# A change to a kernel

A Trainium2 kernel in Tile. Each change is traced through the code before it is run; then its result is given, and at the end why.

## The inputs

From the reference program:

~~~python
D_MODEL = 1024
BATCH = 1
SEQ = 2048
DEPTH = 1
N_Q_HEADS = 8
N_KV_HEADS = 2
HEAD_DIM = 64
WINDOW = 128
ATTN_BLOCK = WINDOW
ROPE_THETA = 10000.0
MLSTM_HEADS = 4
MLSTM_HEAD_DIM = 128
MLSTM_CHUNK = 64
CONV_WIDTH = 4
D_FF = -(-8 * D_MODEL // (3 * 256)) * 256
NORM_EPS = 1e-6
ATTN_Q_WIDTH = N_Q_HEADS * HEAD_DIM
ATTN_KV_WIDTH = N_KV_HEADS * HEAD_DIM
MLSTM_WIDTH = MLSTM_HEADS * MLSTM_HEAD_DIM
IN_SPLIT_SIZES = (ATTN_Q_WIDTH, ATTN_KV_WIDTH, ATTN_KV_WIDTH,
                  MLSTM_WIDTH, MLSTM_WIDTH, MLSTM_WIDTH, MLSTM_WIDTH,
                  MLSTM_HEADS, MLSTM_HEADS, D_MODEL, D_MODEL)
IN_WIDTH = sum(IN_SPLIT_SIZES)
kernel_name = 'hybrid_swa_sink_mlstm_gated_block'
~~~

The reference program's inputs, by name, type and shape:

~~~text
x: float32 [1, 2048, 1024]
c: float32 [1, 1024]
positions: int32 [1, 2048]
w_ada: float32 [1, 1024, 6144]
b_ada: float32 [1, 6144]
g_pre_mix: float32 [1, 1024]
g_post_mix: float32 [1, 1024]
w_in: float32 [1, 1024, 4872]
b_if: float32 [1, 8]
conv_w: float32 [1, 4, 1024]
conv_b: float32 [1, 1024]
attn_sinks: float32 [1, 8]
mlstm_norm_w: float32 [1, 512]
w_branch_attn: float32 [1, 512, 1024]
w_branch_mlstm: float32 [1, 512, 1024]
w_out: float32 [1, 1024, 1024]
g_pre_ffn: float32 [1, 1024]
g_post_ffn: float32 [1, 1024]
w_ffn_gate: float32 [1, 1024, 2816]
w_ffn_up: float32 [1, 1024, 2816]
w_ffn_down: float32 [1, 2816, 1024]
~~~

## The kernel

This version passes the check below. Parts that the changes do not touch are left out, as marked.

~~~python
import math
from contextlib import ExitStack
import numpy as np
import concourse.bass as bass
import concourse.tile as tile
from concourse import mybir
from concourse.masks import make_identity
F32 = mybir.dt.float32
F32R = mybir.dt.float32r
I32 = mybir.dt.int32
U32 = mybir.dt.uint32
AF = mybir.ActivationFunctionType
ALU = mybir.AluOpType
AX = mybir.AxisListType
PSUM = bass.MemoryType.PSUM
P = 128
S = 2048
D = 1024
KD = D // P
TB = 512
NT = TB // P
NBLK = S // TB
FF = 2816
NFF = FF // P
HQ, HKV, HD = 8, 2, 64
GQ = HQ // HKV
MH, MD = 4, 128
EPS = 1e-6
NEG = -1.0e30
L_X, L_HT = 9000.0, 1400.0
L_ROPE, L_ROPEK, L_QK, L_ATT2 = 5000.0, 3000.0, 1500.0, 7000.0
L_GATE, L_SCAN = 3500.0, 6000.0
L_SOFT, L_PT, L_PV = 8000.0, 1300.0, 2000.0
L_ML, L_KW, L_OUT, L_STATE = 2500.0, 2000.0, 1500.0, 1500.0
L_S, L_LN = 1800.0, 5000.0
ADA = [(0, 512, (0, 1)), (512, 256, ()), (768, 256, ())]
ADA_AHEAD = (1, 2, 3)
C_Q, C_K, C_QM, C_KM, C_VM, C_OM, C_IF, C_GA, C_GM = 0, 512, 768, 1280, 1792, 2304, 2816, 2824, 3848
PI = math.pi
def _parts(value, bits):
    out, rest = [], value
    for b in bits:
        if b is None:
            out.append(float(np.float32(rest)))
            break
        e = math.floor(math.log2(abs(rest))) if rest else 0
        q = 2.0 ** (e - b + 1)
        part = math.floor(rest / q) * q
        out.append(part)
        rest -= part
    return out
def decoder_block(ctx: ExitStack, tc: tile.TileContext, a: dict, out: bass.AP, dbg=None):
    nc = tc.nc
    V, A, G, T = nc.vector, nc.scalar, nc.gpsimd, nc.tensor
    x_d = a["x"][0]
    w_in = a["w_in"][0]
    const = ctx.enter_context(tc.tile_pool(name="const", bufs=1))
    wpool = ctx.enter_context(tc.tile_pool(name="wpool", bufs=2))
    hpool = ctx.enter_context(tc.tile_pool(name="hpool", bufs=1))
    small = ctx.enter_context(tc.tile_pool(name="small", bufs=2))
    tpool = ctx.enter_context(tc.tile_pool(name="tpool", bufs=1))
    ps_acc = ctx.enter_context(tc.tile_pool(name="ps_acc", bufs=4, space=PSUM))
    ps_mix = ctx.enter_context(tc.tile_pool(name="ps_mix", bufs=4, space=PSUM))
    p1 = ExitStack()
    mpool = p1.enter_context(tc.tile_pool(name="mpool", bufs=1))
    bpool = p1.enter_context(tc.tile_pool(name="bpool", bufs=9))
    kvp = p1.enter_context(tc.tile_pool(name="kvp", bufs=1))
    uid = [0]
    def nm(s):
        uid[0] += 1
        return f"{s}{uid[0]}"
    def acc_tile():
        return ps_acc.tile([P, 512], F32, tag="acc", name=nm("acc"))
    def mix_tile():
        return ps_mix.tile([P, 512], F32, tag="mix", name=nm("mix"))
    def tx(shape, dtype=F32):
        return tpool.tile(shape, dtype, tag="tx", name=nm("tx"), bufs=6)
    def tm(shape, dtype=F32):
        return mpool.tile(shape, dtype, tag="tm", name=nm("tm"), bufs=9)
    def big(shape, dtype=F32):
        t = bpool.tile([P, 2048], dtype, tag="big", name=nm("big"))
        return t.rearrange("p (k c) -> p k c", k=shape[0])
    w_ada = a["w_ada"][0]
    def load_x(src, big, i):
        xb = big([2, D])
        nc.sync.dma_start(xb, src[i * 256:(i + 1) * 256, :].rearrange("(t p) c -> p t c", p=P))
        return xb
    def load_ada(c0, n):
        kn = 2048 // n
        raws = {0: [], 1: []}
        for k0 in range(0, KD, 4):
            for part in (0, 1):
                if k0 % kn == 0:
                    raws[part].append(big([kn, n]))
                nc.sync.dma_start(raws[part][-1][:, k0 % kn:k0 % kn + 4, :],
                                  w_ada[:, part * D + c0:part * D + c0 + n].rearrange("(p k) c -> p k c", k=KD)[:, k0:k0 + 4, :])
        return {part: [raws[part][k // kn][:, k % kn, :] for k in range(KD)] for part in (0, 1)}
# ... lines 98 to 114 left out
    c_sb = const.tile([P, KD], F32, name="c_sb")
    nc.sync.dma_start(c_sb, a["c"].rearrange("o (p k) -> (o p) k", k=KD))
    b_if = const.tile([P, 8], F32, name="b_if")
    nc.sync.dma_start(b_if, a["b_if"].to_broadcast([P, 8]))
    sinks = const.tile([P, HQ], F32, name="sinks")
    nc.sync.dma_start(sinks, a["attn_sinks"].to_broadcast([P, HQ]))
    ada_raws = {c0: load_ada(c0, n) for c0, n, _ in ADA[:ADA_AHEAD[0]]}
    ident = const.tile([P, P], F32, name="ident")
    make_identity(nc, ident)
    ones = const.tile([P, P], F32, name="ones")
    V.memset(ones, 1.0)
    m_prev = const.tile([P, P], F32, name="m_prev")
    G.affine_select(out=m_prev, in_=ones, pattern=[[1, P]], compare_op=ALU.is_gt, fill=0.0, base=0, channel_multiplier=-1)
    mt_cur = const.tile([P, P], F32, name="mt_cur")
    G.affine_select(out=mt_cur, in_=ones, pattern=[[1, P]], compare_op=ALU.is_ge, fill=0.0, base=0, channel_multiplier=-1)
    mt_prev = const.tile([P, P], F32, name="mt_prev")
    V.tensor_scalar(mt_prev, mt_cur, -1.0, 1.0, op0=ALU.mult, op1=ALU.add)
    cneg = const.tile([P, P], F32, name="cneg")
    V.tensor_scalar(cneg, mt_prev, NEG, None, op0=ALU.mult)
    negc = const.tile([P, P], F32, name="negc")
    G.memset(negc, NEG)
    nhalf = const.tile([P, 4], F32, name="nhalf")
    G.memset(nhalf, -0.5)
    half_pi = const.tile([P, 1], F32, name="half_pi")
    G.memset(half_pi, PI / 2)
    inv_freq = const.tile([P, HD // 2], F32, name="inv_freq")
    for i in range(HD // 2):
        f = np.float32(10000.0) ** np.float32(np.float32(-2.0) * np.float32(i) / np.float32(HD))
        G.memset(inv_freq[:, i:i + 1], float(np.float32(f)))
    cols = const.tile([P, P], F32, name="cols")
    pst = mix_tile()
    T.transpose(pst[:, :P], stack, ident)
    V.tensor_copy(cols, pst[:, :P])
    def col(name, i=0, n=1):
        return cols[:, off[name] + i:off[name] + i + n]
# ... lines 150 to 153 left out
    pos = const.tile([P, S // P], F32, name="pos")
# ... lines 155 to 157 left out
    def mm(o, lhsT, rhs, start, stop):
        n = int(np.prod(rhs.shape[1:]))
        now[0] += max(110.0, n * 0.422) if rhs.dtype == F32R else max(218.0, n * 1.7)
        T.matmul(o, lhsT=lhsT, rhs=rhs, start=start, stop=stop)
    def transpose(o, i):
        now[0] += 110.0
        k = i.shape[0]
        T.transpose(o, i, ident[:k, :k])
    def spawn(gen, delay=0.0):
        st = [now[0] + delay, gen, False]
        streams.append(st)
        return st
    def step(st):
        try:
            st[0] = now[0] + next(st[1])
        except StopIteration:
            st[2] = True
            streams.remove(st)
    def tick():
        while True:
            due = [st for st in streams if st[0] <= now[0]]
            if not due:
                return
            step(min(due, key=lambda st: st[0]))
    def finish(sts):
        for st in sts:
            while not st[2]:
                now[0] = max(now[0], min(q[0] for q in streams))
                tick()
    RAWC = KD * 264
    def raw_tile(shape):
        n = int(np.prod(shape))
        t = wpool.tile([P, RAWC], F32, tag="raw", name=nm("raw"))
        return t[:, :n].rearrange("p (k c) -> p k c", k=shape[0])
    def split(src, shape, pair_heads=False, eng=V):
        n = int(np.prod(shape))
        hi = wpool.tile([P, 1024], F32R, tag="whi", name=nm("whi"))
        lo = wpool.tile([P, 1024], F32R, tag="wlo", name=nm("wlo"))
        hv = hi[:, :n].rearrange("p (k c) -> p k c", k=shape[0])
        lv = lo[:, :n].rearrange("p (k c) -> p k c", k=shape[0])
        if pair_heads:
            for k in range(shape[0]):
                sv = src[:, k, :].rearrange("p (g j d) -> p g j d", g=HKV, d=HD)
                hk, lk = (v[:, k, :].rearrange("p (j g d) -> p g j d", g=HKV, d=HD) for v in (hv, lv))
                A.copy(hk, sv)
                eng.tensor_tensor(lk, sv, hk.bitcast(F32), op=ALU.subtract)
        else:
            A.copy(hv, src)
            eng.tensor_tensor(lv, src, hv.bitcast(F32), op=ALU.subtract)
        return hv, lv
    class Raw:
        def __init__(self, load):
            self.load, self.tile, self.left = load, None, 0
    class Piece:
        def __init__(self, raw, view, shape, mms, pair_heads=False):
            self.raw, self.view, self.shape, self.mms, self.pair_heads = raw, view, shape, mms, pair_heads
            self.wt = None
            raw.left += 1
    def mm3(ps, l, r, first, last):
        mm(ps, l[0], r[0], first, False)
        mm(ps, l[0], r[1], False, False)
        mm(ps, l[1], r[0], False, last)
    def raw_cols(w, nk, c0, n):
        def load():
            t = raw_tile([nk, n])
            nc.sync.dma_start(t, w[:, c0:c0 + n].rearrange("(k p) c -> p k c", p=P))
            return t
        return Raw(load)
    def raw_rows(w, k0, nk, c0):
        def load():
            t = raw_tile([nk, 512])
            nc.sync.dma_start(t, w[k0 * P:(k0 + nk) * P, c0:c0 + 512].rearrange("(k p) c -> p k c", p=P))
            return t
        return Raw(load)
    def feature_tile(raw, view, k, i, rhs, evac):
        def mms(wt):
            ps = acc_tile()
            for kk in range(k):
                mm3(ps, (wt[0][:, kk, :], wt[1][:, kk, :]), rhs(kk), kk == 0, kk == k - 1)
                yield
            evac(i, ps)
        return Piece(raw, view, [k, P], mms)
    def feature_tiles(w, k, c0, n, rhs, evac):
        for i0 in range(0, n, 2):
            raw = raw_cols(w, k, c0 + i0 * P, 2 * P)
            for j in range(2):
                yield feature_tile(raw, lambda t, j=j: t[:, :, j * P:(j + 1) * P], k, i0 + j, rhs, evac)
    def token_group(srcs, nk, n, lhs, evac, pair_heads=False, stagger=1):
        acc = []
        srcs = list(srcs)
        held = []
        def make(si, k0, kc):
            def mms(wt):
                if not acc:
                    acc.extend(acc_tile() for _ in range(NT))
                held.append((wt, k0, kc))
                if len(srcs) - stagger <= si < len(srcs) - 1:
                    return
                for t in range(NT):
                    for w_, k0_, kc_ in held:
                        for j in range(kc_):
                            kk = k0_ + j
                            mm3(acc[t][:, :n], lhs(kk, t), (w_[0][:, j, :], w_[1][:, j, :]), kk == 0, kk == nk - 1)
                            yield
                    if si == len(srcs) - 1:
                        evac(t, acc[t])
                held.clear()
            return mms
        for si, (raw, view, k0, kc) in enumerate(srcs):
            yield Piece(raw, view, [kc, n], make(si, k0, kc), pair_heads)
    def srcs_rows(w, nk, c0):
        for k0 in range(0, nk, 4):
            kn = min(4, nk - k0)
            raw = raw_rows(w, k0, kn, c0)
            for j in range(0, kn, 2):
                yield raw, (lambda t, j=j: t[:, j:j + 2, :]), k0 + j, 2
    def run(items, between):
# ... lines 275 to 282 left out
        def advance():
            nonlocal nload, nsplit
            while True:
                alive = sum(1 for r in raws[max(0, nload - 3):nload] if r.left)
                if nload < len(raws) and alive < 2:
                    between.get(nload, lambda: None)()
                    raws[nload].tile = raws[nload].load()
                    nload += 1
                    continue
                if nsplit < len(pieces) and nsplit < done + 2 and pieces[nsplit].raw.tile is not None:
                    p = pieces[nsplit]
                    p.wt = split(p.view(p.raw.tile), p.shape, p.pair_heads, G if nsplit < 3 else V)
                    p.raw.left -= 1
                    nsplit += 1
# ... lines 297 to 308 left out
    s1 = const.tile([P, KD], F32, name="s1")
    s2 = const.tile([P, KD], F32, name="s2")
    b1 = const.tile([P, 48], F32, name="b1")
    V.tensor_scalar(b1, cols[:, off["b_ada"]:off["b_ada"] + 48], 1.0, None, op0=ALU.add)
    sh1 = const.tile([P, KD], F32, name="sh1")
    sh2 = const.tile([P, KD], F32, name="sh2")
    gg_m = mpool.tile([P, D], F32, name="gg_m")
    gg_f_d = tc.dram_tile([P, D], F32, name="gg_f_d")
    def ada_tail(acc, part, ch, kind):
        c0 = part * D + ch * 256
        ps = mix_tile()
        if kind in ("scale", "shift"):
            for j in range(2):
                mm(ps[:, j:j + 1], acc[:, j * P:(j + 1) * P], ones[:, 0:1], True, True)
            for j in range(2):
                t = ch * 2 + j
                if kind == "scale":
                    dst, g = (s1, "g_pre_mix") if part == 1 else (s2, "g_pre_ffn")
                    V.scalar_tensor_tensor(dst[:, t:t + 1], ps[:, j:j + 1], b1[:, part * 8 + t:part * 8 + t + 1],
                                           col(g, t), op0=ALU.add, op1=ALU.mult)
                else:
                    dst = sh1 if part == 0 else sh2
                    V.tensor_tensor(dst[:, t:t + 1], ps[:, j:j + 1], col("b_ada", part * 8 + t), op=ALU.add)
        else:
            g = "g_post_mix" if part == 2 else "g_post_ffn"
            gb = tx([P, 256])
            nc.sync.dma_start(gb, a[g][:, ch * 256:(ch + 1) * 256].to_broadcast([P, 256]))
            mm(ps[:, :256], ones, acc, True, True)
            if part == 2:
                V.tensor_tensor(gg_m[:, ch * 256:(ch + 1) * 256], ps[:, :256], gb, op=ALU.mult)
            else:
                V.tensor_tensor(gb, ps[:, :256], gb, op=ALU.mult)
                nc.sync.dma_start(gg_f_d[:, ch * 256:(ch + 1) * 256], gb)
    def ada_terms(acc, raw, k0, kn):
        for k in range(kn):
            c_ = c_sb[:, k0 + k:k0 + k + 1]
            if k0 + k == 0:
                V.tensor_scalar(acc, raw[:, k, :], c_, None, op0=ALU.mult)
            else:
                V.scalar_tensor_tensor(acc, raw[:, k, :], c_, acc, op0=ALU.mult, op1=ALU.add)
    def ada_first(c0, n, raws, on_pe):
# ... lines 350 to 353 left out
        for k in range(KD):
            for part in (0, 1):
                if part in on_pe:
                    mm(ps[part][0:1, :n], c_sb[:, k:k + 1], raws[part][k], k == 0, k == KD - 1)
                else:
                    ada_terms(acc[part], raws[part][k].unsqueeze(1), k, 1)
        for part in on_pe:
            A.copy(acc[part][0:1, :], ps[part][0:1, :n])
        for part in (0, 1):
            r = 1 if part in on_pe else P
            for j in range(nt):
                mm(pt[:, part * 8 + j:part * 8 + j + 1], acc[part][:r, j * P:(j + 1) * P], ones[:r, 0:1], True, True)
# ... lines 366 to 368 left out
    def ada_stream(parts, gap):
        for part, kind in parts:
            for ch in range(4):
                c0 = part * D + ch * 256
                acc = small.tile([P, 256], F32, tag="acc_ada", name=nm("acc_ada"), bufs=1)
# ... lines 374 to 385 left out
    def rsqrt_of_sumsq(ss, n):
        ms = small.tile([P, 4], F32, tag="ms", name=nm("ms"), bufs=4)
        V.tensor_scalar(ms[:, :n], ss, 1.0 / D, EPS, op0=ALU.mult, op1=ALU.add)
        r = small.tile([P, 4], F32, tag="rs", name=nm("rs"), bufs=6)
        G.tensor_tensor(r[:, :n], ms[:, :n], nhalf[:, :n], op=ALU.pow)
        return r
    H = {}
    def hprep(key, src, big, s_c, sh_c, first=False):
        hi = hpool.tile([P, KD, TB], F32R, tag="hhi", name=nm("hhi"))
        lo = hpool.tile([P, KD, TB], F32R, tag="hlo", name=nm("hlo"))
        H[key] = hi, lo
        xs = []
        xbs = x_first if first else [load_x(src, big, i) for i in range(2)]
        for i in range(2):
            xb = xbs[i]
            ss = small.tile([P, 4], F32, tag="ss", name=nm("ss"), bufs=4)
            for t in range(2):
                for hf in range(2):
                    junk = tx([P, 512])
                    A.activation(junk, xb[:, t, hf * 512:(hf + 1) * 512], AF.Square, accum_out=ss[:, 2 * hf + t:2 * hf + t + 1])
            V.tensor_tensor(ss[:, 0:2], ss[:, 0:2], ss[:, 2:4], op=ALU.add)
            r = rsqrt_of_sumsq(ss[:, 0:2], 2)
            for t in range(2):
                if first:
                    A.activation(xb[:, t, :], xb[:, t, :], AF.Copy, scale=r[:, t:t + 1])
                else:
                    V.tensor_scalar(xb[:, t, :], xb[:, t, :], r[:, t:t + 1], None, op0=ALU.mult)
                xs.append(xb[:, t, :])
        yield L_X
        for k in range(KD):
            ps = mix_tile()
            for t in range(NT):
                transpose(ps[:, t * P:(t + 1) * P], xs[t][:, k * P:(k + 1) * P])
            A.activation(hi[:, k, :], ps, AF.Identity, scale=s_c[:, k:k + 1], bias=sh_c[:, k:k + 1])
            v = tx([P, 512])
            A.activation(v, ps, AF.Identity, scale=s_c[:, k:k + 1], bias=sh_c[:, k:k + 1])
            (G if first else V).tensor_tensor(lo[:, k, :], v, hi[:, k, :].bitcast(F32), op=ALU.subtract)
            yield L_HT
    def residual_out(nk, lhs, w, keep, resid, gg, dst, stagger=1):
        st = {}
        def evac(hf, t, ps):
            if not st:
                st["ss"] = small.tile([P, 8], F32, tag="ss8", name=nm("ss8"), bufs=2)
                st["keep"] = keep([NT, 512])
            ss = st["ss"]
            junk = tx([P, 512])
            A.activation(junk, ps, AF.Square, accum_out=ss[:, hf * 4 + t:hf * 4 + t + 1])
            y = st["keep"][:, t, :] if hf == 0 else tx([P, 512])
            V.tensor_tensor(y, ps, gg[:, hf * 512:(hf + 1) * 512], op=ALU.mult)
            if hf == 0:
                return
            s = small.tile([P, 1], F32, tag="ss1", name=nm("ss1"), bufs=4)
            V.tensor_tensor(s, ss[:, t:t + 1], ss[:, 4 + t:5 + t], op=ALU.add)
            r = rsqrt_of_sumsq(s, 1)
            for h2 in range(2):
                c = slice(h2 * 512, (h2 + 1) * 512)
                xr = tx([P, 512])
                nc.sync.dma_start(xr, resid[t * P:(t + 1) * P, c])
                if h2:
                    V.scalar_tensor_tensor(xr, y, r[:, 0:1], xr, op0=ALU.mult, op1=ALU.add)
                else:
                    y0 = st["keep"][:, t, :]
                    A.activation(y0, y0, AF.Copy, scale=r[:, 0:1])
                    G.tensor_tensor(xr, y0, xr, op=ALU.add)
                nc.sync.dma_start(dst[t * P:(t + 1) * P, c], xr)
        for hf in range(2):
            yield from token_group(srcs_rows(w, nk, hf * 512), nk, 512, lhs, lambda t, ps, hf=hf: evac(hf, t, ps),
                                   stagger=stagger if hf else 1)
    x1 = [tc.dram_tile([TB, D], F32, name=f"x1_{b}") for b in range(NBLK)]
    def RE(b):
        return V
    def rope_tables(b):
        def t_():
            return tx([P, NT, 32])
        V = RE(b)
        y, t1, t2, fr = t_(), t_(), t_(), t_()
        V.tensor_tensor(y, inv_freq.unsqueeze(1).to_broadcast([P, NT, 32]),
                        pos[:, b * NT:(b + 1) * NT].unsqueeze(2).to_broadcast([P, NT, 32]), op=ALU.mult)
        MAG = 1.5 * 2.0 ** 23
        def rnd(dst, src, step, scale=None):
            if scale is None:
                V.tensor_scalar(dst, src, MAG * step, None, op0=ALU.add)
            else:
                V.tensor_scalar(dst, src, scale, MAG * step, op0=ALU.mult, op1=ALU.add)
            V.tensor_scalar(dst, dst, -MAG * step, None, op0=ALU.add)
        first = True
        for e in (20, 8):
            rnd(t1, y, 2.0 ** e)
            V.tensor_tensor(y, y, t1, op=ALU.subtract)
            turns = (2.0 ** e) / (2.0 * PI)
            f = turns - round(turns)
            fa = round(f * 4096.0) / 4096.0
            fb = round((f - fa) * 2.0 ** 24) / 2.0 ** 24
            fc = f - fa - fb
            sc = 2.0 ** -e
            rnd(t2, t1, 1.0, scale=fa * sc)
            V.scalar_tensor_tensor(t2, t1, fa * sc, t2, op0=ALU.mult, op1=ALU.subtract)
            if first:
                V.tensor_copy(fr, t2)
            else:
                V.tensor_tensor(fr, fr, t2, op=ALU.add)
            V.scalar_tensor_tensor(fr, t1, fb * sc, fr, op0=ALU.mult, op1=ALU.add)
            V.scalar_tensor_tensor(fr, t1, fc * sc, fr, op0=ALU.mult, op1=ALU.add)
            first = False
        rnd(t1, fr, 1.0)
        V.tensor_tensor(fr, fr, t1, op=ALU.subtract)
        p1, p2, p3 = _parts(2.0 * PI, (12, 12, None))
        def reduce_(z):
            rnd(t1, z, 1.0, scale=1.0 / (2.0 * PI))
            for p_ in (p1, p2, p3):
                V.scalar_tensor_tensor(z, t1, -p_, z, op0=ALU.mult, op1=ALU.add)
        reduce_(y)
        V.scalar_tensor_tensor(y, fr, 2.0 * PI, y, op0=ALU.mult, op1=ALU.add)
        reduce_(y)
        lim = float(np.nextafter(np.float32(PI), np.float32(0)))
        V.tensor_scalar(y, y, -lim, lim, op0=ALU.max, op1=ALU.min)
        V.scalar_tensor_tensor(t2, y, -1.0, y, op0=ALU.mult, op1=ALU.min)
        sin = small.tile([P, NT, 32], F32, tag="sin", name=nm("sin"), bufs=1)
        cos = small.tile([P, NT, 32], F32, tag="cos", name=nm("cos"), bufs=1)
        A.activation(sin, y, AF.Sin)
        A.activation(cos, t2, AF.Sin, bias=half_pi[:, 0:1])
        return sin, cos
    kth = kvp.tile([P, P + TB], F32R, name="kth")
    ktl = kvp.tile([P, P + TB], F32R, name="ktl")
    vat = kvp.tile([P, NT + 1, P], F32, name="vat")
    vmt = kvp.tile([P, NT, MH, MD + 1], F32, name="vmt")
    for t in range(NT):
        V.memset(vmt[:, t, :, MD:MD + 1], 1.0)
    hist = kvp.tile([P, 8, 3], F32, name="hist")
    V.memset(hist, 0.0)
    gt = kvp.tile([P, NT, 36], F32, name="gt")
    V.memset(gt, 0.0)
    rw = kvp.tile([68, TB], F32, name="rw")
    V.memset(rw, 0.0)
    mrow = kvp.tile([MH, TB + 1], F32, name="mrow")
    V.memset(mrow, 0.0)
    C = {}
    def c_tile(n):
        C[n] = kvp.tile([P, MH, MD + 1], F32, tag="cst", name=nm("cst"), bufs=3)
        return C[n]
    hp0 = hprep(0, x_d[0:TB, :], big, s1, sh1, first=True)
    next(hp0)
    tables = {0: rope_tables(0)}
    def first_h(c0, n, on_pe):
        ada_first(c0, n, ada_raws[c0], on_pe)
        for _ in range(n // P):
            next(hp0)
    w_ba = a["w_branch_attn"][0]
    w_bm = a["w_branch_mlstm"][0]
    def block(b):
        R = {}
        def lhs_h(kk, t):
            return tuple(p_[:, kk, t * P:(t + 1) * P] for p_ in H[b])
        def rhs_h(kk):
            return tuple(p_[:, kk, :] for p_ in H[b])
        def big_of(key, dtype=F32):
            if key not in R:
                R[key] = big([4, TB], dtype)
            return R[key]
        def rope(ps, heads, t):
            sin, cos = tables[b]
            W = heads * HD
            raw = tm([P, W])
            A.copy(raw, ps[:, :W])
            src = raw.rearrange("p (h u f) -> p h u f", u=2, f=32)
            cb = cos[:, t, :].unsqueeze(1).to_broadcast([P, heads * 2, 32])
            sb = sin[:, t, :].unsqueeze(1).to_broadcast([P, heads, 32])
            y = tm([P, W])
            z = tm([P, W])
            zz = z.rearrange("p (h u f) -> p h u f", u=2, f=32)
            yy = y.rearrange("p (h u f) -> p h u f", u=2, f=32)
            V.tensor_tensor(y.rearrange("p (h f) -> p h f", f=32), raw.rearrange("p (h f) -> p h f", f=32), cb, op=ALU.mult)
            V.tensor_tensor(zz[:, :, 0, :], src[:, :, 1, :], sb, op=ALU.mult)
            V.tensor_tensor(zz[:, :, 1, :], src[:, :, 0, :], sb, op=ALU.mult)
            V.tensor_tensor(yy[:, :, 0, :], yy[:, :, 0, :], zz[:, :, 0, :], op=ALU.subtract)
            V.tensor_tensor(yy[:, :, 1, :], yy[:, :, 1, :], zz[:, :, 1, :], op=ALU.add)
            return y
        def q_stream(t, y):
            yield L_ROPE
            qth, qtl = big_of("qth", F32R), big_of("qtl", F32R)
            pt = mix_tile()
            for j in range(GQ):
                transpose(pt[:, j * P:(j + 1) * P], y[:, j * P:(j + 1) * P])
            pv = pt.rearrange("p (j t) -> p j t", j=GQ)
            hi = qth[:, :, t * P:(t + 1) * P]
            A.activation(hi, pv, AF.Copy, scale=HD ** -0.5)
            V.scalar_tensor_tensor(qtl[:, :, t * P:(t + 1) * P], pv, HD ** -0.5, hi.bitcast(F32), op0=ALU.mult, op1=ALU.subtract)
        R["qk"] = []
        def evac_q(t, ps):
            R["qk"].append(spawn(q_stream(t, rope(ps, HQ, t))))
        yield from token_group(srcs_rows(w_in, KD, C_Q), KD, 512, lhs_h, evac_q, pair_heads=True)
        def carry():
            if b > 0:
                V.tensor_copy(kth[:, :P], kth[:, TB:TB + P].bitcast(F32))
                V.tensor_copy(ktl[:, :P], ktl[:, TB:TB + P].bitcast(F32))
                V.tensor_copy(vat[:, 0, :], vat[:, NT, :])
        yield carry
        def load_kv():
            raw = raw_tile([KD, 264])
            nc.sync.dma_start(raw[:, :, :256], w_in[:, C_K:C_K + 256].rearrange("(k p) c -> p k c", p=P))
            nc.sync.dma_start(raw[:, :, 256:], w_in[:, C_IF:C_IF + 8].rearrange("(k p) c -> p k c", p=P))
            return raw
        def k_stream(t, y):
            yield L_ROPEK
            pt = mix_tile()
            transpose(pt[:, :P], y)
            hi = kth[:, (t + 1) * P:(t + 2) * P]
            A.copy(hi, pt[:, :P])
            V.tensor_tensor(ktl[:, (t + 1) * P:(t + 2) * P], pt[:, :P], hi.bitcast(F32), op=ALU.subtract)
        def evac_kv(t, ps):
            V.tensor_tensor(gt[:, t, 0:4], ps[:, 256:260], b_if[:, 0:4], op=ALU.add)
            V.tensor_tensor(gt[:, t, 32:36], ps[:, 260:264], b_if[:, 4:8], op=ALU.add)
            A.copy(vat[:, t + 1, :], ps[:, 128:256])
            R["qk"].append(spawn(k_stream(t, rope(ps, HKV, t))))
        raw_kv = Raw(load_kv)
        yield from token_group([(raw_kv, (lambda r, j=j: r[:, j:j + 2, :]), j, 2) for j in range(0, KD, 2)], KD, 264, lhs_h, evac_kv)
        def gates():
            fv = gt[:, :, 32:36]
            e_, u_, d_, l_, n_ = [small.tile([P, NT, 4], F32, tag=f"sp{i}", name=nm("sp"), bufs=1) for i in range(5)]
            V.scalar_tensor_tensor(e_, fv, -1.0, fv, op0=ALU.mult, op1=ALU.min)
            A.activation(e_, e_, AF.Exp)
            V.tensor_scalar(u_, e_, 1.0, None, op0=ALU.add)
            A.activation(l_, u_, AF.Ln)
            V.tensor_scalar(d_, u_, -1.0, None, op0=ALU.add)
            V.tensor_tensor(d_, e_, d_, op=ALU.subtract)
            V.reciprocal(n_, u_)
            V.tensor_tensor(d_, d_, n_, op=ALU.mult)
            V.tensor_tensor(l_, l_, d_, op=ALU.add)
            V.scalar_tensor_tensor(fv, fv, 0.0, l_, op0=ALU.min, op1=ALU.subtract)
            yield L_GATE
            pg = mix_tile()
            for t in range(NT):
                transpose(pg[:36, t * P:(t + 1) * P], gt[:, t, :])
            lf = tm([MH, TB])
# ... lines 620 to 622 left out
            bc_ = tm([MH, TB])
            for t in range(NT):
                cs = slice(t * P, (t + 1) * P)
                V.tensor_tensor_scan(bc_[:, cs], ones[:MH, :], lf[:, cs], 0.0, op0=ALU.mult, op1=ALU.add)
            if b > 0:
                V.tensor_copy(mrow[:, 0:1], mrow[:, TB:TB + 1])
            V.tensor_tensor_scan(mrow[:, 1:], lf, ig, mrow[:, 0:1], op0=ALU.add, op1=ALU.max)
            V.tensor_tensor(rw[0:4, :], ig, bc_, op=ALU.subtract)
            V.tensor_tensor(rw[32:36, :], bc_, mrow[:, 1:], op=ALU.subtract)
            V.tensor_scalar(rw[64:68, :], mrow[:, 1:], -1.0, None, op0=ALU.mult)
            sm = small.tile([MH, 8], F32, tag="sm", name=nm("sm"), bufs=1)
            V.tensor_copy(sm[:, 0:4], mrow[:, 0:TB].rearrange("p (c t) -> p c t", t=P)[:, :, 0])
# ... lines 635 to 639 left out
            mp = small.tile([P, MH, 8], F32, tag="mp", name=nm("mp"), bufs=1)
            nc.sync.dma_start(mp, sm_d.unsqueeze(0).to_broadcast([P, MH, 8]))
            yield L_SCAN
            pc_ = mix_tile()
            for t in range(NT):
                transpose(pc_[:, t * 68:(t + 1) * 68], rw[:, t * P:(t + 1) * P])
            cl = small.tile([P, NT, 3, 4], F32, tag="cl", name=nm("cl"), bufs=1)
            pv_ = pc_[:, :NT * 68].rearrange("p (t w) -> p t w", t=NT)
            for i in range(3):
                V.tensor_copy(cl[:, :, i, :], pv_[:, :, 32 * i:32 * i + 4])
            ex = small.tile([P, 3, NT, MH], F32, tag="ex", name=nm("ex"), bufs=1)
# ... lines 651 to 656 left out
        def attention(t):
# ... lines 658 to 660 left out
            qs = slice(t * P, (t + 1) * P)
            k0 = P if first else 0
            ks = slice(t * P + k0, t * P + 2 * P)
            mx = small.tile([P, HQ], F32, tag="mx", name=nm("mx"))
            nm_ = small.tile([P, HQ], F32, tag="nmx", name=nm("nmx"))
            sums = small.tile([P, HQ], F32, tag="sums", name=nm("sums"))
            es = small.tile([P, HQ], F32, tag="es", name=nm("es"))
            banks = {}
            sc = {g: tm([P, GQ, P]) for g in range(2)}
            for jj in range(2):
                for g in range(2):
# ... lines 672 to 678 left out
                for g in range(2):
                    bv = banks[g, jj].rearrange("p (u k) -> p u k", u=2)
                    dst = sc[g][:, 2 * jj:2 * jj + 2, :]
                    A.copy(dst, bv[:, :, P:])
                    mk = m_prev.bitcast(U32).unsqueeze(1).to_broadcast([P, 2, P])
                    V.copy_predicated(dst, mk, negc.unsqueeze(1).to_broadcast([P, 2, P]) if first else bv[:, :, :P])
                if jj == 0:
                    yield 0
            for g in range(2):
                hs = slice(g * GQ, (g + 1) * GQ)
                V.tensor_reduce(mx[:, hs], sc[g], axis=AX.X, op=ALU.max)
            V.tensor_tensor(mx, mx, sinks, op=ALU.max)
            V.tensor_scalar(nm_, mx, -1.0, None, op0=ALU.mult)
            V.tensor_tensor(es, sinks, mx, op=ALU.subtract)
            A.activation(es, es, AF.Exp)
            for g in range(2):
                for j in range(GQ):
                    hd = g * GQ + j
                    A.activation(sc[g][:, j, :], sc[g][:, j, :], AF.Exp, bias=nm_[:, hd:hd + 1], accum_out=sums[:, hd:hd + 1])
                hs = slice(g * GQ, (g + 1) * GQ)
                V.tensor_tensor(sums[:, hs], sums[:, hs], es[:, hs], op=ALU.add)
                V.reciprocal(sums[:, hs], sums[:, hs])
                G.tensor_tensor(sc[g], sc[g], sums[:, hs].unsqueeze(2).to_broadcast([P, GQ, P]), op=ALU.mult)
            yield L_SOFT
            pcs, pps = [], []
            for g in range(2):
                pt = mix_tile()
                for j in range(GQ):
                    transpose(pt[:, j * P:(j + 1) * P], sc[g][:, j, :])
                pc = tm([P, GQ, P])
                ptv = pt.rearrange("p (j q) -> p j q", j=GQ)
                V.tensor_tensor(pc, ptv, mt_cur.unsqueeze(1).to_broadcast([P, GQ, P]), op=ALU.mult)
                pcs.append(pc)
                if not first:
                    pp = tm([P, GQ, P])
                    V.tensor_tensor(pp, ptv, mt_prev.unsqueeze(1).to_broadcast([P, GQ, P]), op=ALU.mult)
                    pps.append(pp)
                yield L_PT if g == 0 else L_PV
            yps = mix_tile()
            for src_, tt, st_, sp_ in ((pcs, t + 1, True, first), (pps, t, False, True)):
                for g, p_ in enumerate(src_):
                    mm(yps[g * 64:(g + 1) * 64, :], vat[:, tt, g * 64:(g + 1) * 64], p_.rearrange("p j q -> p (j q)"), st_, sp_)
            now[0] -= 1500.0
            yv = yps.rearrange("p (j q) -> p j q", j=GQ)
            A.copy(yah[:, :, qs], yv)
            V.tensor_tensor(yal[:, :, qs], yv, yah[:, :, qs].bitcast(F32), op=ALU.subtract)
        def attention_pair(ts):
            for t in ts:
                yield from attention(t)
                yield 500.0
        def stage2():
            finish(R["qk"])
            R["att"] = [spawn(attention_pair((0, 2)), L_QK), spawn(attention_pair((1, 3)), L_QK + L_ATT2)]
            R["gs"] = [spawn(gates(), L_QK)]
            if b == 0:
                R["ada_m"] = [spawn(ada_stream([(2, "gate")], 5000.0))]
        yield stage2
        def evac_v(t, ps):
            A.copy(vmt[:, t, :, :MD], ps.rearrange("p (h d) -> p h d", h=MH))
        yield from token_group(srcs_rows(w_in, KD, C_VM), KD, 512, lhs_h, evac_v)
        def evac_ga(i, ps):
            A.copy(big_of(("ga", i // 4))[:, i % 4, :], ps)
        yield from feature_tiles(w_in, KD, C_GA, KD, rhs_h, evac_ga)
        def evac_qk(i, ps):
# ... lines 743 to 751 left out
            A.activation(sg, ac, AF.Sigmoid)
            dst = big_of("qm" if i < 4 else "km")[:, i % 4, :]
            V.scalar_tensor_tensor(dst, ac, 1.0 if i < 4 else MD ** -0.5, sg, op0=ALU.mult, op1=ALU.mult)
        yield lambda: finish(R["att"] + R["gs"])
        yield from feature_tiles(w_in, KD, C_QM, 8, rhs_h, evac_qk)
        def evac_o(i, ps):
            om = big_of("om")[:, i, :]
            A.activation(om, ps, AF.Sigmoid)
            V.tensor_scalar(om, om, col("norm_w", i), None, op0=ALU.mult)
        yield from feature_tiles(w_in, KD, C_OM, 4, rhs_h, evac_o)
        def chunk_state(c):
            negm_d, mp, cl, ex = R["gates"]
            qm, km = R["qm"], R["km"]
            cs = slice(c * P, (c + 1) * P)
            n_ = b * NT + c
            Cnew = c_tile(n_ + 1)
            nb = tm([P, MH, P])
            nc.sync.dma_start(nb, negm_d[:, cs].unsqueeze(0).to_broadcast([P, MH, P]))
            pk = mix_tile()
            for hh in range(MH):
                transpose(pk[:, hh * P:(hh + 1) * P], km[:, hh, cs])
            kw = tm([P, MH, P])
            V.tensor_tensor(kw, pk.rearrange("p (h d) -> p h d", h=MH), ex[:, 0, c, :].unsqueeze(2).to_broadcast([P, MH, P]), op=ALU.mult)
            wd = tm([P, MH, P])
            for hh in range(MH):
                V.scalar_tensor_tensor(wd[:, hh, :], nb[:, hh, :], cl[:, c, 0, hh:hh + 1], cneg, op0=ALU.add, op1=ALU.min)
            A.activation(wd, wd, AF.Exp)
            qs_ = None
            if n_ > 0:
                qs_ = tm([P, MH, P])
                G.tensor_tensor(qs_, nb, mp[:, :, c].unsqueeze(2).to_broadcast([P, MH, P]), op=ALU.add)
                A.activation(qs_, qs_, AF.Exp)
                G.tensor_tensor(qs_, qs_, qm[:, :, cs], op=ALU.mult)
# ... lines 785 to 789 left out
            for hh in range(MH):
                o = pcn[hh // 2][:, (hh % 2) * 129:(hh % 2) * 129 + 129]
                if n_ == 0:
                    V.tensor_copy(Cnew[:, hh, :], o)
                else:
                    V.scalar_tensor_tensor(Cnew[:, hh, :], C[n_][:, hh, :], ex[:, 2, c, hh:hh + 1], o, op0=ALU.mult, op1=ALU.add)
        def chunk_out(c):
# ... lines 797 to 799 left out
            cs = slice(c * P, (c + 1) * P)
            n_ = b * NT + c
            wd, qs_ = R["w", c]
            pS = mix_tile()
# ... lines 804 to 807 left out
            den = small.tile([P, MH], F32, tag="den", name=nm("den"))
            st = small.tile([P, MH, 6], F32, tag="st", name=nm("st"))
            mv = small.tile([P, MH, 2], F32, tag="mv", name=nm("mv"))
            vr = small.tile([P, MH], F32, tag="vr", name=nm("vr"))
# ... lines 812 to 821 left out
            for hh in range(MH):
                V.bn_aggr(mv[:, hh, :], st[:, hh, :])
            V.scalar_tensor_tensor(den, den, -1.0, den, op0=ALU.mult, op1=ALU.max)
            V.tensor_tensor(den, den, ex[:, 1, c, :], op=ALU.max)
            V.reciprocal(den, den)
            V.tensor_tensor(vr, mv[:, :, 1], den, op=ALU.mult)
            V.tensor_tensor(vr, vr, den, op=ALU.mult)
            V.tensor_scalar(vr, vr, EPS, None, op0=ALU.add)
            cf = small.tile([P, MH], F32, tag="cf", name=nm("cf"))
            G.tensor_tensor(cf, vr, nhalf[:, :MH], op=ALU.pow)
            V.tensor_tensor(cf, cf, den, op=ALU.mult)
            ym = tm([P, MH, P])
            for hh in range(MH):
                o = pn[hh // 2][:, (hh % 2) * 129:(hh % 2) * 129 + P]
                V.tensor_scalar(ym[:, hh, :], o, mv[:, hh, 0:1], cf[:, hh:hh + 1], op0=ALU.subtract, op1=ALU.mult)
            yield L_LN
            py = mix_tile()
# ... lines 839 to 842 left out
            A.copy(ymh[:, :, cs], yt)
            V.tensor_tensor(yml[:, :, cs], yt, ymh[:, :, cs].bitcast(F32), op=ALU.subtract)
        def mlstm():
            outs = []
            for c in range(NT):
                yield from chunk_state(c)
                outs.append(spawn(chunk_out(c), L_OUT))
                yield L_STATE
            R["outs"] = outs
        def stage4():
            for i in range(2):
                A.activation(R["ga", i], R["ga", i], AF.Sigmoid)
            R["ml"] = [spawn(mlstm(), L_ML)]
        yield stage4
        def branch_tiles(w, perm, rhs, evac):
            for i0 in range(0, KD, 4):
                def load(i0=i0):
                    raw = raw_tile([4, 512])
                    if perm:
                        for g in range(2):
                            nc.sync.dma_start(raw[g * 64:(g + 1) * 64],
                                              w[g * 256:(g + 1) * 256, i0 * P:i0 * P + 512].rearrange("(j d) c -> d j c", d=64))
                    else:
                        nc.sync.dma_start(raw, w[:, i0 * P:i0 * P + 512].rearrange("(k p) c -> p k c", p=P))
                    return raw
                raw = Raw(load)
                for i2 in range(0, 4, 2):
                    def mms(wt, i=i0 + i2):
                        hi, lo = rhs()
                        for j in range(2):
                            ps = acc_tile()
                            for kk in range(4):
                                mm3(ps, tuple(p_[:, kk, j * P:(j + 1) * P] for p_ in wt), (hi[:, kk, :], lo[:, kk, :]), kk == 0, kk == 3)
                                yield
                            evac(i + j, ps)
                    yield Piece(raw, (lambda t, i2=i2: t[:, :, i2 * P:(i2 + 2) * P]), [4, 256], mms)
        def evac_a(i, ps):
            g_ = R["ga", i // 4][:, i % 4, :]
            V.tensor_tensor(g_, ps, g_, op=ALU.mult)
        yield from branch_tiles(w_ba, True, lambda: (R["yah"], R["yal"]), evac_a)
        def evac_gm(i, ps):
            A.copy(big_of(("gm", i // 4))[:, i % 4, :], ps)
        yield from feature_tiles(w_in, KD, C_GM, KD, rhs_h, evac_gm)
        def stage5():
            finish(R["ml"])
            finish(R["outs"])
            for i in range(2):
                A.activation(R["gm", i], R["gm", i], AF.Sigmoid)
        yield stage5
        def evac_m(i, ps):
            g_ = R["gm", i // 4][:, i % 4, :]
            hi, lo = big_of(("mh", i // 4), F32R)[:, i % 4, :], big_of(("ml", i // 4), F32R)[:, i % 4, :]
            V.tensor_tensor(g_, ps, g_, op=ALU.mult)
            V.tensor_tensor(g_, g_, R["ga", i // 4][:, i % 4, :], op=ALU.add)
            A.copy(hi, g_)
            V.tensor_tensor(lo, g_, hi.bitcast(F32), op=ALU.subtract)
        yield from branch_tiles(w_bm, False, lambda: (R["ymh"], R["yml"]), evac_m)
        def stage6():
            if b == 0:
                finish(R["ada_m"])
                R_ada.append(spawn(ada_stream([(4, "scale"), (3, "shift"), (5, "gate")], 12000.0)))
            if b + 1 < NBLK:
                R["hp"] = spawn(hprep(b + 1, x_d[(b + 1) * TB:(b + 2) * TB, :], big, s1, sh1))
                tables[b + 1] = rope_tables(b + 1)
            else:
                finish(R_ada)
                R["hp"] = spawn(hprep("f0", x1[0], big, s2, sh2))
# ... lines 910 to 915 left out
    F = {}
    def open_ffn():
        p1.close()
        bpool2 = ctx.enter_context(tc.tile_pool(name="bpool2", bufs=3))
        F["apool"] = ctx.enter_context(tc.tile_pool(name="apool", bufs=1))
        def big2(shape, dtype=F32):
            t = bpool2.tile([P, 2048], dtype, tag="big2", name=nm("big2"))
            return t.rearrange("p (k c) -> p k c", k=shape[0])
        F["big"] = big2
        F["gg"] = F["apool"].tile([P, D], F32, name="gg_f")
        nc.sync.dma_start(F["gg"], gg_f_d)
    def ffn(b):
        R = {}
        def start():
            R["ah"] = F["apool"].tile([P, NFF, TB], F32R, tag="ah", name=nm("ah"))
            R["al"] = F["apool"].tile([P, NFF, TB], F32R, tag="al", name=nm("al"))
        yield start
        def rhs_h(kk):
            return tuple(p_[:, kk, :] for p_ in H[f"f{b}"])
        def evac_g(i, ps):
            R["g"] = ps
        def evac_u(i, ps):
            sg = tx([P, TB])
            A.activation(sg, R["g"], AF.Sigmoid)
            V.tensor_tensor(sg, R["g"], sg, op=ALU.mult)
            V.tensor_tensor(sg, ps, sg, op=ALU.mult)
            A.copy(R["ah"][:, i, :], sg)
            V.tensor_tensor(R["al"][:, i, :], sg, R["ah"][:, i, :].bitcast(F32), op=ALU.subtract)
        for i0 in range(0, NFF, 2):
            rg, ru = raw_cols(wg, KD, i0 * P, 2 * P), raw_cols(wu, KD, i0 * P, 2 * P)
            for j in range(2):
                for raw, evac in ((rg, evac_g), (ru, evac_u)):
                    yield feature_tile(raw, lambda t, j=j: t[:, :, j * P:(j + 1) * P], KD, i0 + j, rhs_h, evac)
        last = b + 1 == NBLK
        def nxt():
            if not last:
                R["hp"] = spawn(hprep(f"f{b + 1}", x1[b + 1], F["big"], s2, sh2))
        yield nxt
        yield from residual_out(NFF, lambda kk, t: (R["ah"][:, kk, t * P:(t + 1) * P], R["al"][:, kk, t * P:(t + 1) * P]),
                                wdn, lambda s_: F["big"](s_), x1[b], GG(), out[b * TB:(b + 1) * TB, :], stagger=2 if last else 1)
        if not last:
            yield lambda: finish([R["hp"]])
    class GG:
        def __getitem__(self, k):
            return F["gg"][k]
    def program():
        for ch in ADA:
            yield lambda ch=ch: first_h(*ch)
        for b in range(NBLK):
            yield from block(b)
        yield open_ffn
        for b in range(NBLK):
            yield from ffn(b)
    run(program(), {i: lambda i=i: ada_raws.update({c0: load_ada(c0, n) for c0, n, _ in ADA[ADA_AHEAD[i - 1]:ADA_AHEAD[i]]}) for i in (1, 2)})
_INS = ["x", "c", "positions", "w_ada", "b_ada", "g_pre_mix", "g_post_mix", "w_in", "b_if", "conv_w", "conv_b",
        "attn_sinks", "mlstm_norm_w", "w_branch_attn", "w_branch_mlstm", "w_out", "g_pre_ffn", "g_post_ffn",
        "w_ffn_gate", "w_ffn_up", "w_ffn_down"]
def build(nc, aps, out):
    with tile.TileContext(nc, schedule_with_timeline_sim=True) as tc, ExitStack() as ctx:
        decoder_block(ctx, tc, aps, out[0])
def kernel(**inputs):
# ... lines 977 to 980 left out
    for name in _INS:
        arr = np.ascontiguousarray(inputs[name])
        arrays[f"in_{name}_dram"] = arr
        aps[name] = nc.dram_tensor(f"in_{name}_dram", arr.shape, mybir.dt.from_np(arr.dtype), kind="ExternalInput").ap()
    out = nc.dram_tensor("out_0_dram", (1, S, D), F32, kind="ExternalOutput").ap()
# ... lines 986 to 989 left out
~~~

## The check

Each version is built for the chip and then run in the instruction-level simulator with its race detector on. The run must end, and the outputs must be finite and agree with the reference within bounds. A version can fail by a data race, a semaphore race, a deadlock, NaN or inf, wrong values, a read of memory that it has not written, or a refusal by the build. The simulator fills memory that was never written with NaN and refuses most reads of bytes that still belong to an earlier tile. Tile gives a tile its slot at its first write; tiles of one tag take their slots in the order in which the code first writes them, while other ready work may be reordered; a deadlock over slots is found when the kernel is built.

## Change 1, to the kernel above

~~~diff
--- before.py
+++ after.py
@@ -33,8 +33,8 @@
 L_SOFT, L_PT, L_PV = 8000.0, 1300.0, 2000.0
 L_ML, L_KW, L_OUT, L_STATE = 2500.0, 2000.0, 1500.0, 1500.0
 L_S, L_LN = 1800.0, 5000.0
-ADA = [(0, 512, (0, 1)), (512, 256, ()), (768, 256, ())]
-ADA_AHEAD = (1, 2, 3)
+ADA = [(0, 256, (0,)), (256, 256, ()), (512, 256, ()), (768, 256, ())]
+ADA_AHEAD = (1, 3, 4)
 C_Q, C_K, C_QM, C_KM, C_VM, C_OM, C_IF, C_GA, C_GM = 0, 512, 768, 1280, 1792, 2304, 2816, 2824, 3848
 PI = math.pi
 def _parts(value, bits):
@@ -452,26 +452,30 @@
             yield from token_group(srcs_rows(w, nk, hf * 512), nk, 512, lhs, lambda t, ps, hf=hf: evac(hf, t, ps),
                                    stagger=stagger if hf else 1)
     x1 = [tc.dram_tile([TB, D], F32, name=f"x1_{b}") for b in range(NBLK)]
-    def RE(b):
-        return V
     def rope_tables(b):
         def t_():
             return tx([P, NT, 32])
-        V = RE(b)
-        y, t1, t2, fr = t_(), t_(), t_(), t_()
-        V.tensor_tensor(y, inv_freq.unsqueeze(1).to_broadcast([P, NT, 32]),
+        E = V if b else G
+        y, t1, t2, t3, fr = t_(), t_(), t_(), t_(), t_()
+        def stt(o, i0, sc_, i1, op0, op1):
+            if b:
+                V.scalar_tensor_tensor(o, i0, sc_, i1, op0=op0, op1=op1)
+            else:
+                G.tensor_scalar(t3, i0, sc_, None, op0=op0)
+                G.tensor_tensor(o, t3, i1, op=op1)
+        E.tensor_tensor(y, inv_freq.unsqueeze(1).to_broadcast([P, NT, 32]),
                         pos[:, b * NT:(b + 1) * NT].unsqueeze(2).to_broadcast([P, NT, 32]), op=ALU.mult)
         MAG = 1.5 * 2.0 ** 23
         def rnd(dst, src, step, scale=None):
             if scale is None:
-                V.tensor_scalar(dst, src, MAG * step, None, op0=ALU.add)
+                E.tensor_scalar(dst, src, MAG * step, None, op0=ALU.add)
             else:
-                V.tensor_scalar(dst, src, scale, MAG * step, op0=ALU.mult, op1=ALU.add)
-            V.tensor_scalar(dst, dst, -MAG * step, None, op0=ALU.add)
+                E.tensor_scalar(dst, src, scale, MAG * step, op0=ALU.mult, op1=ALU.add)
+            E.tensor_scalar(dst, dst, -MAG * step, None, op0=ALU.add)
         first = True
         for e in (20, 8):
             rnd(t1, y, 2.0 ** e)
-            V.tensor_tensor(y, y, t1, op=ALU.subtract)
+            E.tensor_tensor(y, y, t1, op=ALU.subtract)
             turns = (2.0 ** e) / (2.0 * PI)
             f = turns - round(turns)
             fa = round(f * 4096.0) / 4096.0
@@ -479,26 +483,26 @@
             fc = f - fa - fb
             sc = 2.0 ** -e
             rnd(t2, t1, 1.0, scale=fa * sc)
-            V.scalar_tensor_tensor(t2, t1, fa * sc, t2, op0=ALU.mult, op1=ALU.subtract)
+            stt(t2, t1, fa * sc, t2, op0=ALU.mult, op1=ALU.subtract)
             if first:
-                V.tensor_copy(fr, t2)
+                E.tensor_copy(fr, t2)
             else:
-                V.tensor_tensor(fr, fr, t2, op=ALU.add)
-            V.scalar_tensor_tensor(fr, t1, fb * sc, fr, op0=ALU.mult, op1=ALU.add)
-            V.scalar_tensor_tensor(fr, t1, fc * sc, fr, op0=ALU.mult, op1=ALU.add)
+                E.tensor_tensor(fr, fr, t2, op=ALU.add)
+            stt(fr, t1, fb * sc, fr, op0=ALU.mult, op1=ALU.add)
+            stt(fr, t1, fc * sc, fr, op0=ALU.mult, op1=ALU.add)
             first = False
         rnd(t1, fr, 1.0)
-        V.tensor_tensor(fr, fr, t1, op=ALU.subtract)
+        E.tensor_tensor(fr, fr, t1, op=ALU.subtract)
         p1, p2, p3 = _parts(2.0 * PI, (12, 12, None))
         def reduce_(z):
             rnd(t1, z, 1.0, scale=1.0 / (2.0 * PI))
             for p_ in (p1, p2, p3):
-                V.scalar_tensor_tensor(z, t1, -p_, z, op0=ALU.mult, op1=ALU.add)
+                stt(z, t1, -p_, z, op0=ALU.mult, op1=ALU.add)
         reduce_(y)
-        V.scalar_tensor_tensor(y, fr, 2.0 * PI, y, op0=ALU.mult, op1=ALU.add)
+        stt(y, fr, 2.0 * PI, y, op0=ALU.mult, op1=ALU.add)
         reduce_(y)
         lim = float(np.nextafter(np.float32(PI), np.float32(0)))
-        V.tensor_scalar(y, y, -lim, lim, op0=ALU.max, op1=ALU.min)
+        E.tensor_scalar(y, y, -lim, lim, op0=ALU.max, op1=ALU.min)
         V.scalar_tensor_tensor(t2, y, -1.0, y, op0=ALU.mult, op1=ALU.min)
         sin = small.tile([P, NT, 32], F32, tag="sin", name=nm("sin"), bufs=1)
         cos = small.tile([P, NT, 32], F32, tag="cos", name=nm("cos"), bufs=1)
~~~

### Trace

1. Inventory.
- Constants: `ADA` goes from three chunks (512, 256, 256) to four of 256. Chunk 0 has `on_pe=(0,)` instead of `(0, 1)`. `ADA_AHEAD` becomes `(1, 3, 4)`. Touched: `big` tiles (bpool, 9 slots), the `mix` banks used by `ada_first`, and the `next(hp0)` counts.
- `RE` is deleted. `rope_tables` gets `E = V if b else G`, one more `tx` tile `t3` and a helper `stt`. Touched: tag `tx` (6 slots), GpSimd, VectorE.
- `rnd`, the subtract lines, the copy and the clamp move to `E`. The fused multiply-combine lines go through `stt`. The final `t2` line stays on `V`.

2. Chunk coverage. Does every column get a scale and shift, and does `hp0` advance the right number of times? Starts are 0, 256, 512 and 768, each 256 wide, which covers 1024. `first_h` runs `n // P` = 2 times `next(hp0)` per chunk, so 8 in all; before it was 4+2+2 = 8. The `next(hp0)` issued earlier stopped at `yield L_X`. Chunk 0 drives k=0,1, chunk 256 drives k=2,3, and chunk 768 drives k=6,7. Column k of `s1` and `sh1` belongs to chunk k//2, so each k follows its own `ada_first`. The generator is not exhausted, since the last step stops at `yield L_HT` for k=7.

3. Are the raws present when `first_h` looks them up? Before `run`, `ADA[:1]` gives key 0. The dictionary has i=1: `ADA[1:3]`, keys 256 and 512, and i=2: `ADA[3:4]`, key 768. They fire when `nload` is 1 and 2. Previously the second item needed i=1 and the third needed i=2. Now the second and third items need i=1 and the fourth needs i=2, so no item needs its load earlier than before. In the printed part of `advance`, raw 0 and raw 1 load while `alive < 2`. Pieces 0 and 1 both belong to raw 0 and satisfy `nsplit < done + 2`, so raw 0 reaches `left` 0 and raw 2 loads in the same call. Where `run` first calls `advance` is left out; under either placement the new demand is no stricter.

4. `load_ada(c0, 256)`: kn = 8. At k0=0, `k0 % kn == 0` makes one `big([8, 256])` per part. At k0=4 the same tile receives `[:, 4:8, :]`. The returned list uses `raws[part][0][:, k, :]` for k 0..7. Each DMA fills four k rows of 256, so all 2048 columns are written before being read. Chunk 0 now has this form too, already the form of the later chunks.

5. Could the `big` slots deadlock? `x_first` is created in left-out lines; `load_x` makes one tile per call and `hprep` reads two, so two tiles. Then come 2+2+2+2 ada tiles, ten in total against nine slots. Before it was 2+4+2+2, also ten. The tenth is chunk 768 part 1, and it waits for a release. The x tiles are held until the k=7 transposes, which the code issues after chunk 768, so x is not counted on here. Chunk 0's two raws are last read by the matmuls and `ada_terms` of `ada_first(0, ...)`. Those inputs (`c_sb`, chunk 0 raws) were DMAed earlier on the sync queue than the waiting DMA. So a slot frees without the tenth tile. Later first writes such as `qth` come after all four chunks. No cycle appears.

6. Mixed `on_pe=(0,)`. Part 0: `mm(ps[0][0:1, :256], c_sb[:, k:k+1], raws[0][k], k == 0, k == 7)`, K=128, M=1, N=256, 1 KiB in one bank. Then `A.copy(acc[0][0:1, :], ps[0][0:1, :256])`. Part 1: `ada_terms(acc[1], raw.unsqueeze(1), k, 1)`; at k=0 it overwrites, later it accumulates, over all 128 partitions. In the tail `r = 1 if part in on_pe else P` picks row 0 for part 0 and all rows for part 1. Only row 0 of `acc[0]` is written, and only row 0 is read. Both write 128 partitions of separate columns of `pt` (0,1 and 8,9). Each is a single start-and-stop group, so clearing the bank's bits destroys no data, as the Trainium skill's PSUM page states: `first_mm` clears bits, not data. The allocations in `ada_first` and its last lines are left out; the printed lines index by `part in on_pe`, which handles the mix.

7. The `tx` tag. For b=0 five tiles live: y, t1, t2, t3, fr, against six slots. First writes in code: y (multiply), t1 (first `rnd`), t2 (second `rnd`), then t3 in `stt`, then fr (`E.tensor_copy`). Does anything in the middle of the rope need another `tx` tile that waits on the rope? The code between them allocates none; `sin` and `cos` are in `small`. The preceding junk tiles each have just one Square activation on x and free without the rope. The following `v` tiles of `hprep` come after rope's writes and can use the sixth slot or wait for the rope, which needs only `pos`, `inv_freq` and the constant `half_pi`. This holds.

8. For b>0 `t3` is created but never written or read, since `stt` takes the `V` branch. A slot is given at first write, so it takes none, and live count stays four. With stage 6's `rope_tables(b + 1)` the slot pressure is therefore as before.

9. `stt` arithmetic for b=0. Fused form: (i0 op0 sc) op1 i1. Split: `t3 = i0 op0 sc`, then `o = t3 op1 i1`. For `stt(t2, t1, fa*sc, t2, mult, subtract)` the order is t3 − t2, as before. With o equal to i1 (t2, fr, y) the tensor_tensor reads and writes the same elements in place. t3 aliases no operand, because i0 is t1 or fr. The extra fp32 store rounds the product to fp32; VectorE computes in fp32, and the skill's GpSimd page says the ordinary elementwise path computes in fp32 too. Products with fa and the 12-bit p1, p2 are built to be exact, so a rounding there changes nothing; products with fb, fc and p3 are small corrections. `MAG` rounding depends on fp32 add: `MAG*step` with op0 mult, op1 add, then −MAG. It holds on GpSimd if each of the two ops rounds to fp32; the skill does not state this per op for GpSimd, and even a single rounding gives a nearby integer, equally valid because the residual is taken against the same t1. For t2 the integer chosen is also subtracted from the product.

10. Engine legality. All operands of the moved lines (`y`, t tiles, `inv_freq`, `pos`) are SBUF fp32, so GpSimd's lack of PSUM is not met. Mult, add, subtract, max and min are ordinary arithmetic; the fused instruction is kept off GpSimd. Broadcast inputs are stride-zero views, and GpSimd already takes such views in `chunk_state`. `tensor_scalar` on `G` is not seen elsewhere in the printed lines, a small remaining doubt.

11. Ordering. Consecutive GpSimd ops each read the same partitions they wrote; dependencies through tiles carry semaphores from Tile anyway. The hand-over is `G` clamp on y, then `V.scalar_tensor_tensor(t2, y, ...)`, then the Sin activations: tracked reads of y and t2. `inv_freq` is written by `G.memset` per column before. The name `V` in `rope_tables` is now the outer one, as the local assignment is gone. `RE` has no other printed use.

12. GpSimd also does the first three splits and `hprep` first-block subtracts. None of the rope lines depends on them, so their order changes only time.

13. Forecast. No certain fault was found. The riskiest new accesses are the mixed reduction of chunk 0, closed by `r = 1 if part in on_pe else P`, and the tenth `big` tile, closed by the release of chunk 0's raws. Leftover doubt lies in hidden lines of `ada_first` and in GpSimd `tensor_scalar`. The version should pass.

Verdict before the run: it passes the check (chance of passing: 87 in 100).

### Result

The version passed the check.

## Why change 1 passed

A near version was refused by the build:

~~~text
AssertionError: tensor_tensor on nc.gpsimd: min with in0 dt.float32, in1 dt.float32 and out dt.float32 has no Pool-engine datapath: with a floating-point out the Pool engine runs only pow, or add, subtract and mult on floating-point inputs (neuron-cc: NCC_IBIR766 "the Pool engine only supports pow/add/subtract/mult for float TensorTensor", or NCC_IXCG966 / NCC_IXCG083 when in0 is a 32- or 64-bit integer); use nc.vector.tensor_tensor
  line 979, in build: decoder_block(ctx, tc, aps, out[0])
  line 532, in decoder_block: tables = {0: rope_tables(0)}
  line 506, in rope_tables: stt(t2, y, -1.0, y, op0=ALU.mult, op1=ALU.min)
  line 465, in stt: G.tensor_tensor(o, t3, i1, op=op1)
~~~

From that version to this one:

~~~diff
--- before.py
+++ after.py
@@ -504,5 +504,5 @@
         lim = float(np.nextafter(np.float32(PI), np.float32(0)))
         E.tensor_scalar(y, y, -lim, lim, op0=ALU.max, op1=ALU.min)
-        stt(t2, y, -1.0, y, op0=ALU.mult, op1=ALU.min)
+        V.scalar_tensor_tensor(t2, y, -1.0, y, op0=ALU.mult, op1=ALU.min)
         sin = small.tile([P, NT, 32], F32, tag="sin", name=nm("sin"), bufs=1)
         cos = small.tile([P, NT, 32], F32, tag="cos", name=nm("cos"), bufs=1)
~~~

The change moves most of the block 0 rope arithmetic to `G`. It could most easily have broken on the per-engine operator set, which the message states: with a floating-point output, a Pool `tensor_tensor` runs only pow, or add, subtract and mult on floating-point inputs. The pages printed here do not give that list.

In `stt`, for b=0, `op1` goes to `G.tensor_tensor(o, t3, i1, op=op1)`. Every call left in the passing version gives `op1` as subtract or add. The direct `E.tensor_tensor` calls use mult, subtract and add. Max and min reach `G` only through `E.tensor_scalar(y, y, -lim, lim, op0=ALU.max, op1=ALU.min)`, a different instruction, which the build accepted.

The one fused line of `rope_tables` whose second operator is min stays `V.scalar_tensor_tensor(t2, y, -1.0, y, op0=ALU.mult, op1=ALU.min)`. The near version wrote it as `stt(t2, y, -1.0, y, op0=ALU.mult, op1=ALU.min)`. With b=0 the helper splits this into a Pool multiply and a Pool `tensor_tensor` min, and the assertion names that call through `rope_tables(0)`. For b>0 the same text would have taken the `V` branch; that is not run on its own.

On a chip. No chip run of this version is shown, and a pass in the simulator leaves that open.

The trace in hindsight. Step 10 is where the real risk lay, and it closed it only in part. False there: "Mult, add, subtract, max and min are ordinary arithmetic". As a claim of legality on `G` it fails for min in a float `tensor_tensor`, by the message. The trace never listed the operators that `stt` sends there, though step 1 noted that the `t2` line stays on `V`.

The result settles step 10's doubt over `tensor_scalar` on `G` for the build, and step 9's rounding within the check's bounds.

Steps 3, 5 and 6 rested partly on left-out lines of `run`, `x_first` and `ada_first`. The printed counts of steps 5 and 7 recount correctly: ten `big` tiles before and after against nine slots, and five `tx` tiles against six.

To carry over. When a helper splits a fused VectorE instruction into GpSimd ones, list every operator its call sites pass and check each against what that exact GpSimd instruction allows: a float `tensor_tensor` takes only pow, add, subtract and mult, though `tensor_scalar` with max and min was accepted here.
